# A change to a kernel

A Trainium2 kernel in Tile. Each change is traced through the code before it is run; then its result is given, and at the end why.

## The inputs

From the reference program:

~~~python
D_MODEL = 4096
BATCH = 1
SEQ = 256
DEPTH = 1
MIX_WIDTH = D_MODEL
CONV_WIDTH = MIX_WIDTH // 2
ATTN_WIDTH = MIX_WIDTH - CONV_WIDTH
HEAD_DIM = 128
N_Q_HEADS = ATTN_WIDTH // HEAD_DIM
N_KV_HEADS = max(1, N_Q_HEADS // 4)
GQA_GROUP = N_Q_HEADS // N_KV_HEADS
KV_WIDTH = N_KV_HEADS * HEAD_DIM
WINDOW = 128
BLOCK = 128
DN_ALPHA = (2.0 * DEPTH) ** 0.25
DN_BETA = (8.0 * DEPTH) ** -0.25
LN_EPS = 1e-5
NEG_INF = -1e30
OFF_CB = 0
OFF_CC = OFF_CB + CONV_WIDTH
OFF_CH = OFF_CC + CONV_WIDTH
OFF_CZ = OFF_CH + CONV_WIDTH
OFF_Q = OFF_CZ + CONV_WIDTH
OFF_K = OFF_Q + ATTN_WIDTH
OFF_V = OFF_K + KV_WIDTH
OFF_AZ = OFF_V + KV_WIDTH
PROJ_WIDTH = OFF_AZ + ATTN_WIDTH
kernel_name = "hybrid_shortconv_swa_deepnorm_encoder"
_drawn_inputs = setup_inputs
def setup_inputs(seed: int = 0) -> dict:
    key = jax.random.key(seed)
    ks = jax.random.split(key, 10)
    x = jax.random.normal(ks[0], (BATCH, SEQ, D_MODEL), jnp.float32)
    emb_ln_g = 1.0 + 0.02 * jax.random.normal(ks[1], (D_MODEL,), jnp.float32)
    emb_ln_b = 0.02 * jax.random.normal(ks[2], (D_MODEL,), jnp.float32)
    col_scale = (jnp.ones((PROJ_WIDTH,), jnp.float32)
                 .at[OFF_CH:OFF_CZ].set(DN_BETA)
                 .at[OFF_V:OFF_AZ].set(DN_BETA))
    w_in = (jax.random.normal(ks[3], (DEPTH, D_MODEL, PROJ_WIDTH), jnp.float32)
            * (D_MODEL ** -0.5) * col_scale)
    conv_w = jax.random.normal(ks[4], (DEPTH, 3, CONV_WIDTH), jnp.float32) * (3.0 ** -0.5)
    sink = 0.5 * jax.random.normal(ks[5], (DEPTH, N_Q_HEADS), jnp.float32)
    w_out = (jax.random.normal(ks[6], (DEPTH, MIX_WIDTH, D_MODEL), jnp.float32)
             * (MIX_WIDTH ** -0.5) * DN_BETA)
    ln_g = 1.0 + 0.02 * jax.random.normal(ks[7], (DEPTH, D_MODEL), jnp.float32)
    ln_b = 0.02 * jax.random.normal(ks[8], (DEPTH, D_MODEL), jnp.float32)
    return {"x": x, "emb_ln_g": emb_ln_g, "emb_ln_b": emb_ln_b, "w_in": w_in,
            "conv_w": conv_w, "sink": sink, "w_out": w_out, "ln_g": ln_g, "ln_b": ln_b}
def setup_inputs(seed=0):
    import zlib
    import numpy as np
    out = dict(_drawn_inputs(seed))
    spreads = {}
    factors = {'emb_ln_g': 2.707, 'emb_ln_b': 2.752, 'sink': 64.0, 'ln_g': 7.968, 'ln_b': 7.991}
    for name, (base, spread) in spreads.items():
        noise = np.random.default_rng([zlib.crc32(name.encode()), seed]).standard_normal(out[name].shape)
        drawn = base * np.exp(spread * noise) if base else spread * noise
        out[name] = __import__('jax').numpy.asarray(drawn.astype(out[name].dtype))
    for name, factor in factors.items():
        out[name] = (out[name] * factor).astype(out[name].dtype)
    return out
~~~

## The kernel

This version passes the check below.

~~~python
import math
from contextlib import ExitStack
import concourse.bass as bass
import concourse.tile as tile
from concourse import mybir
from concourse._compat import with_exitstack
F32 = mybir.dt.float32
F32R = mybir.dt.float32r
AF = mybir.ActivationFunctionType
ALU = mybir.AluOpType
AX = mybir.AxisListType
P = 128
D = 4096
S = 256
KT = D // P
HEADS = 16
GROUP = 4
CONV_T = 16
WINDOW = 128
LN_EPS = 1e-5
ALPHA = 2.0 ** 0.25
NEG = -1e32
HK = KT // 2
PIECE = HK * P
CHUNKS = [512] * 7 + [256] * 2
Y_ORDER = list(range(16, 32)) + list(range(16))
C_CB, C_CC, C_CH, C_CZ, C_Q, C_K, C_V, C_AZ = 0, 4, 8, 12, 16, 20, 21, 22
NG = HEADS // GROUP
W = 512
PK = PIECE // W
NPC = KT // PK
IN_ORDER = [C_K, C_V]
for _g in range(NG):
    IN_ORDER += [C_AZ + _g, C_Q + _g]
for _c in range(NG):
    IN_ORDER += [C_CC + _c, C_CH + _c, C_CZ + _c, C_CB + _c]
HW = W // 2
HT = S // 2
NP = 7
NP1 = 4
PAIRS = [0, 0, NP1] + [NP] * (len(IN_ORDER) - 3)
ORDERS = {0: "s" * 8, NP1: "sssSSsSsSs", NP: "sSShSsSSsSSs"}
OUT = 100
OP = 4
OUT_ORDERS = ["s" * 8] * 2 + ["sSsSsSsSss"] * 4 + ["s" * 8, "", ""]
N_W = 3
def units(ci):
    q, p, us = -(-2 * PAIRS[ci] // PK), 0, []
    for u in ORDERS[PAIRS[ci]]:
        if u == "s":
            us.append(("in", ci, q))
            q += 1
        elif u == "h":
            us.append(("half", ci, PAIRS[ci]))
        else:
            us.append(("pair", ci, p))
            p += 1
    assert q == NPC and p == PAIRS[ci]
    return us
def out_units(n):
    if CHUNKS[n] < W:
        return [("out", OUT + n, q) for q in range(KT * CHUNKS[n] // PIECE)]
    q, p, us = 2 * npairs(OUT + n) // PK, 0, []
    for u in OUT_ORDERS[n]:
        if u == "s":
            us.append(("out", OUT + n, q))
            q += 1
        else:
            us.append(("opair", OUT + n, p))
            p += 1
    assert q == NPC
    return us
def npairs(ci):
    return PAIRS[ci] if ci < OUT else OUT_ORDERS[ci - OUT].count("S")
IN_STEPS = [u for ci in range(len(IN_ORDER)) for u in units(ci)]
IN_PIECES = [u[1:] for u in IN_STEPS if u[0] == "in"]
N_IN = len(IN_STEPS)
OUT_STEPS = [u for n in range(len(CHUNKS)) for u in out_units(n)]
ALL_PAIRS = [u[1:] for u in IN_STEPS + OUT_STEPS if u[0] in ("pair", "half", "opair")]
OUT_PIECES = [u[1:] for u in OUT_STEPS if u[0] == "out"]
@with_exitstack
def encoder_kernel(ctx: ExitStack, tc: tile.TileContext, x, emb_g, emb_b, wi, ws, conv_w, sink, wo, ln_g, ln_b, out):
    nc = tc.nc
    PSUM = bass.MemoryType.PSUM
    const = ctx.enter_context(tc.tile_pool(name="const", bufs=1))
    wpool = ctx.enter_context(tc.tile_pool(name="wpool", bufs=3))
    small = ctx.enter_context(tc.tile_pool(name="small", bufs=4))
    ps_acc = ctx.enter_context(tc.tile_pool(name="ps_acc", bufs=4, space=PSUM))
    pps = ExitStack()
    ps_att = pps.enter_context(tc.tile_pool(name="ps_att", bufs=4, space=PSUM))
    ps_p = None
    dram = ctx.enter_context(tc.tile_pool(name="dram", bufs=1, space=bass.MemoryType.DRAM))
    yd = [dram.tile([P, GROUP, S], F32, name=f"yd{q}") for q in range(NPC - 1)]
    ctx.enter_context(tc.manual_schedule())
    steps = IN_STEPS + OUT_STEPS
    chunks = []
    for n, w in enumerate(CHUNKS):
        chunks.append((sum(CHUNKS[:n]), w, PIECE // w, steps.index(out_units(n)[0])))
    is_pair = lambda j: steps[j][0] in ("pair", "opair")
    raw, wh, wl = {}, {}, {}
    psc = pw = pc = R = None
    extra = []
    user = {}
    in_R = [(steps.index(("opair", OUT + 4, OP - 1)) + 1, "R0"), (steps.index(("opair", OUT + 4, OP - 1)) + 1, "R1"),
            (steps.index(("out", OUT + 6, NPC - 1)), "R2")]
    def w_bufs(j):
        bs = [(wpool, f"w{k}") for k in range(N_W)] + (extra if j < N_IN else [])
        if j >= N_IN and R is not None:
            late = j > in_R[0][0]
            bs += [(None, name) for last, name in in_R if j <= last and late == (name == "R2")]
        last_user = lambda b: max(u for c, u in user.items() if c == b or b[1] == "R2" and c[0] is None) if (
            b in user or b[1] == "R2") else -1
        return min((last_user(b), k) for k, b in enumerate(bs)), bs
    def load(j, to=None):
        kind, a, b = steps[j]
        if to is None:
            (_, k), bs = w_bufs(j)
            pool, name = bs[k]
            user[bs[k]] = j
            if pool is None:
                to = raw[j] = {"R0": R[:, 0, D // 2:D], "R1": R[:, 1, D // 2:D], "R2": R[:, :, 3 * D // 4:D]}[name]
            else:
                to = raw[j] = pool.tile([P, PIECE], F32, name=name, bufs=1)
        src = {"in": (wi, IN_PIECES), "out": (wo, OUT_PIECES)}.get(kind, (ws, ALL_PAIRS))
        src = src[0][src[1].index((a, b))]
        if len(to.shape) == 3:
            if is_pair(j):
                nc.sync.dma_start(out=to[:, 0, :], in_=src)
            else:
                nc.sync.dma_start(out=to, in_=src.rearrange("p (i n) -> p i n", i=2))
        else:
            nc.sync.dma_start(out=to[:, 0:src.shape[1]], in_=src)
    def loads(j):
        nonlocal nxt
        while nxt < len(steps) and nxt <= j + 7:
            (u, _), bs = w_bufs(nxt)
            if u > j + (2 if len(bs) > N_W else 3):
                break
            load(nxt)
            nxt += 1
    def sums(j):
        if j >= len(steps) or not is_pair(j):
            return
        if len(raw[j].shape) == 3:
            r0, r1 = (raw[j][:, i, :].rearrange("p (b w) -> p b w", w=HW) for i in range(2))
            r = lambda k: (r1 if k >= 4 else r0)[:, k % 4, :]
            s01 = r1[:, 0:2, :]
            b12, b22 = r0[:, 0:1, :], r0[:, 1:3, :]
        else:
            t = raw[j].rearrange("p (b w) -> p b w", w=HW)
            r = lambda k: t[:, k, :]
            s01, b12, b22 = t[:, 4:6, :], t[:, 0:1, :], t[:, 1:3, :]
        nc.vector.tensor_tensor(s01, b22, b12.to_broadcast([P, 2, HW]), op=ALU.add)
        nc.vector.tensor_tensor(r(6), r(5), r(1), op=ALU.add)
        nc.vector.tensor_tensor(r(7), r(6), r(3), op=ALU.add)
    def part(j, t):
        if len(raw[j].shape) == 3:
            return t if len(t.shape) == 3 else t.rearrange("p (i n) -> p i n", i=2)
        return t[:, HW:] if is_pair(j) else t[:, 0:4 * HW] if steps[j][0] == "half" else t
    def half_tile(j, name):
        if j < len(steps) - 1:
            return wpool.tile([P, PIECE], F32R, name=name)
        (_, k), bs = w_bufs(j)
        user[bs[k]] = j
        return bs[k][0].tile([P, PIECE], F32R, name=bs[k][1], bufs=1)
    def split_hi(j):
        wh[j] = half_tile(j, "whi")
        nc.scalar.activation(part(j, wh[j]), part(j, raw[j]), AF.Copy)
    def split_lo(j):
        wl[j] = half_tile(j, "wlo")
        nc.vector.tensor_tensor(part(j, wl[j]), part(j, raw[j]), part(j, wh[j]).bitcast(F32), op=ALU.subtract)
        raw.pop(j)
    def split(j):
        if j < len(steps):
            split_hi(j)
            split_lo(j)
    ident = const.tile([P, P], F32, name="ident")
    nc.gpsimd.memset(ident, 1.0)
    nc.gpsimd.affine_select(ident, ident, pattern=[[1, P]], base=0, channel_multiplier=-1,
                            compare_op=ALU.is_equal, fill=0.0)
    cw = const.tile([P, CONV_T, 3], F32, name="cw")
    sk = const.tile([P, HEADS], F32, name="sk")
    xT = const.tile([P, KT, 2 * S], F32R, name="xT")
    musd = const.tile([P, 2, 4], F32, name="musd")
    eps_t = const.tile([P, 1], F32, name="eps_t")
    nc.vector.memset(eps_t, LN_EPS)
    acc = {}
    def mm(j):
        _, ci, q = steps[j]
        hi, lo = wh.pop(j), wl.pop(j)
        first = j == 0 or steps[j - 1][1] != ci
        last = j == N_IN - 1 or steps[j + 1][1] != ci
        pk, k0 = (2, 2 * q) if steps[j][0] == "half" else (PK, q * PK)
        for k in range(pk):
            kt = k0 + k
            for i in range(2):
                if first and k == 0:
                    acc[ci, i] = ps_acc.tile([P, W], F32, name="acc")
                a = acc[ci, i]
                xh, xl = xT[:, kt, i * P:(i + 1) * P], xT[:, kt, S + i * P:S + (i + 1) * P]
                hk, lk = hi[:, k * W:(k + 1) * W], lo[:, k * W:(k + 1) * W]
                nc.tensor.matmul(a, xh, hk, start=(first and k == 0), stop=False)
                nc.tensor.matmul(a, xh, lk, start=False, stop=False)
                nc.tensor.matmul(a, xl, hk, start=False, stop=(last and k == PK - 1))
    pacc, SC = {}, None
    def mm_pair(j):
        _, ci, p = steps[j]
        hi, lo = (t.pop(j).rearrange("p (b w) -> p b w", w=HW) for t in (wh, wl))
        last = p == npairs(ci) - 1
        if p == 0:
            for k in range(2):
                pacc[ci, k] = ps_p.tile([P, 2, HW], F32, name="pacc")
        a, b = 2 * p, 2 * p + 1
        x = lambda kt, i: (xT[:, kt, i * HT:(i + 1) * HT], xT[:, kt, (2 + i) * HT:(3 + i) * HT])
        sc = lambda n: (SC[p][:, 0, n, :], SC[p][:, 1, n, :])
        p0, p1, c0, c1 = pacc[ci, 0], pacc[ci, 1], acc[ci, 0], acc[ci, 1]
        for (ah, al), w, o, opens, closes in (
                (x(a, 0), 2, p0[:, 0, :], True, False), (x(b, 0), 3, c0[:, 0:HW], False, False),
                (sc(2), 1, c0[:, HW:W], False, False), (x(b, 1), 7, c1[:, 0:HW], False, False),
                (sc(0), 5, p1[:, 1, :], True, False), (x(a, 1) if ci < OUT else sc(3), 6, p0[:, 1, :], False, True),
                (sc(1), 4, p1[:, 0, :], False, True)):
            nc.tensor.matmul(o, ah, hi[:, w, :], start=(opens and p == 0), stop=False)
            nc.tensor.matmul(o, ah, lo[:, w, :], start=False, stop=False)
            nc.tensor.matmul(o, al, hi[:, w, :], start=False, stop=(closes and last))
    def small_chain(i, dst):
        v = small.tile([P, 1], F32, name="v", bufs=1)
        y = small.tile([P, 1], F32, name="y0", bufs=1)
        t = small.tile([P, 1], F32, name="t", bufs=1)
        nc.scalar.activation(y, dst[:, i, 1:2], AF.Abs_reciprocal_sqrt, bias=eps_t)
        nc.vector.tensor_scalar(v, dst[:, i, 1:2], LN_EPS, -0.5, op0=ALU.add, op1=ALU.mult)
        nc.vector.scalar_tensor_tensor(t, y, v, y, op0=ALU.mult, op1=ALU.mult)
        nc.vector.scalar_tensor_tensor(dst[:, i, 2:3], t, 1.5, y, op0=ALU.add, op1=ALU.mult)
        nc.vector.scalar_tensor_tensor(dst[:, i, 3:4], dst[:, i, 0:1], -1.0, dst[:, i, 2:3], op0=ALU.mult, op1=ALU.mult)
    with tc.tile_pool(name="pro", bufs=1) as pro:
        warm = small.tile([P, 1], F32, name="sd", bufs=1)
        nc.scalar.activation(warm, eps_t, AF.Abs_reciprocal_sqrt)
        xs = [pro.tile([P, D], F32, name=f"x{i}") for i in range(2)]
        hT = pro.tile([P, KT, S], F32, name="hT")
        g_c = pro.tile([P, KT], F32, name="g_c")
        b_c = pro.tile([P, KT], F32, name="b_c")
        def x_load(i, *cols):
            for c0, c1 in zip(cols, cols[1:]):
                nc.sync.dma_start(out=xs[i][:, c0:c1], in_=x[i * P:(i + 1) * P, c0:c1])
        def first_load(h):
            sl = slice(h * PIECE // 2, (h + 1) * PIECE // 2)
            nc.sync.dma_start(out=first[1][:, sl], in_=wi[IN_PIECES.index(steps[1][1:])][:, sl])
        first = [wpool.tile([P, PIECE], F32, name=f"first{j}", tag="whi") for j in range(2)]
        x_load(0, 0, 1024, 2048, 3072, 3584, 3840, 4096)
        nc.sync.dma_start(out=g_c, in_=emb_g)
        nc.sync.dma_start(out=b_c, in_=emb_b)
        load(0, first[0])
        x_load(1, 0, 1024, 2048)
        first_load(0)
        x_load(1, 2048, 3072, 4096)
        first_load(1)
        for j in range(2, 4):
            load(j)
        nc.sync.dma_start(out=cw, in_=conv_w)
        nc.sync.dma_start(out=sk, in_=bass.AP(tensor=sink.tensor, offset=sink.offset, ap=[[0, P], [1, HEADS]]))
        for j in range(4, 2 + N_W):
            load(j)
        NQ = KT // 4
        S_PARTS = [c * 512 for c in range(NQ)] + [D - 256, D]
        st = [pro.tile([P, NQ + 1, 6], F32, name=f"st{i}") for i in range(2)]
        def stats(i, c):
            nc.vector.bn_stats(st[i][:, c, :], xs[i][:, S_PARTS[c]:S_PARTS[c + 1]])
        def stats_end(i):
            nc.vector.bn_aggr(musd[:, i, 0:2], st[i])
            small_chain(i, musd)
        def norm(i, q):
            sl = slice(q * 512, (q + 1) * 512)
            nc.vector.tensor_scalar(xs[i][:, sl], xs[i][:, sl], musd[:, i, 0:1], musd[:, i, 2:3],
                                    op0=ALU.subtract, op1=ALU.mult)
        def transp(i, q, pool, name):
            pt = pool.tile([P, 4, P], F32, name=name)
            for k in range(4):
                kt = q * 4 + k
                nc.tensor.transpose(pt[:, k, :], xs[i][:, kt * P:(kt + 1) * P], ident)
            return pt
        def turned1(i, q, pt):
            for k in range(4):
                kt = q * 4 + k
                nc.scalar.activation(hT[:, kt, i * P:(i + 1) * P], pt[:, k, :], AF.Identity, scale=g_c[:, kt:kt + 1],
                                     bias=b_c[:, kt:kt + 1])
        pair = {}
        def transp2(q, tiles=(0, 1)):
            for half in range(2):
                if tiles[0] == 0:
                    pair[q, half] = ps_att.tile([P, 2, S], F32, name="att")
                for k in range(2):
                    kt = q * 4 + half * 2 + k
                    for i in tiles:
                        nc.tensor.transpose(pair[q, half][:, k, i * P:(i + 1) * P], xs[i][:, kt * P:(kt + 1) * P],
                                            ident)
        def turned2(q):
            for half in range(2):
                pt = pair.pop((q, half))
                for k in range(2):
                    kt = q * 4 + half * 2 + k
                    nc.scalar.activation(hT[:, kt, :], pt[:, k, :], AF.Identity, scale=g_c[:, kt:kt + 1],
                                         bias=b_c[:, kt:kt + 1])
        for i in range(2):
            acc[0, i] = ps_acc.tile([P, W], F32, name="acc")
        def first_mm(q, i, k0=0, k1=PK):
            for k in range(k0, k1):
                kt = q * PK + k
                nc.tensor.matmul(acc[0, i], hT[:, kt, i * P:(i + 1) * P], first[q][:, k * W:(k + 1) * W],
                                 start=(kt == 0), stop=False)
        def x_split(q):
            sl = slice(q * 4, q * 4 + 4)
            nc.vector.tensor_copy(xT[:, sl, 0:S], hT[:, sl, :])
            nc.vector.tensor_tensor(xT[:, sl, S:2 * S], hT[:, sl, :], xT[:, sl, 0:S].bitcast(F32), op=ALU.subtract)
        for c in range(NQ + 1):
            stats(0, c)
        stats_end(0)
        wu = ps_att.tile([P, 512], F32, name="att")
        for _ in range(2):
            nc.tensor.matmul(wu, ident, xs[0][:, 3072:3584], start=True, stop=True)
        t0 = []
        for q in range(2):
            norm(0, q)
            t0.append(transp(0, q, ps_att, "att"))
        for q in range(2):
            turned1(0, q, t0[q])
        first_mm(0, 0)
        first_mm(1, 0, 0, 2)
        for q in range(2, NQ):
            norm(0, q)
        for c in range(NQ + 1):
            stats(1, c)
        transp2(2, (0,))
        transp2(3, (0,))
        first_mm(1, 0, 2, 4)
        stats_end(1)
        for q in range(NQ):
            norm(1, q)
        t1 = [transp(1, q, ps_acc, "acc") for q in range(2)]
        transp2(2, (1,))
        turned1(1, 0, t1[0])
        split_hi(2)
        first_mm(0, 1)
        transp2(3, (1,))
        turned1(1, 1, t1[1])
        first_mm(1, 1)
        turned2(2)
        split_lo(2)
        load(5)
        x_split(2)
        turned2(3)
        x_split(3)
        split(3)
        load(6)
        transp2(4)
        mm(2)
        turned2(4)
        x_split(4)
        split(4)
        load(7)
        transp2(5)
        mm(3)
        turned2(5)
        x_split(5)
        split(5)
        load(8)
        transp2(6)
        mm(4)
        turned2(6)
        x_split(6)
        split(6)
        load(9)
        transp2(7)
        mm(5)
        turned2(7)
        x_split(7)
        split(7)
        load(10)
        mm(6)
        split(8)
        load(11)
        x_split(0)
        split(9)
        load(12)
        x_split(1)
    n_pro = 7
    ph, phs = ExitStack(), ExitStack()
    psc = ctx.enter_context(tc.tile_pool(name="psc", bufs=1))
    sc_tiles = [psc.tile([P, n, 2, 3, HT], F32R, name=name) for n, name in ((NP - 2, "SC"), (2, "SC2"))]
    SC = [sc_tiles[p // (NP - 2)][:, p % (NP - 2), :, :, :] for p in range(NP)]
    pw = phs.enter_context(tc.tile_pool(name="pw", bufs=1))
    extra.append((pw, "w6"))
    pa = ph.enter_context(tc.tile_pool(name="pa", bufs=1))
    tab = pa.tile([P, 2, S], F32, name="tab")
    pps.close()
    ps_att = pps.enter_context(tc.tile_pool(name="ps_att2", bufs=2, space=PSUM))
    ps_p = pps.enter_context(tc.tile_pool(name="ps_p", bufs=2, space=PSUM))
    def build_tab():
        ti = pa.tile([P, 2, S], F32, name="ti", tag="s")
        nc.gpsimd.iota(ti, pattern=[[-P, 2], [1, S]], base=0, channel_multiplier=-1,
                       allow_small_or_imprecise_dtypes=True)
        tf = pa.tile([P, 2, S], F32, name="tf", tag="p", bufs=2)
        nc.vector.tensor_scalar(tf, ti, -1.0, None, op0=ALU.mult)
        nc.vector.tensor_tensor(tf, tf, ti, op=ALU.max)
        nc.vector.tensor_scalar(ti, tf, float(WINDOW), NEG, op0=ALU.is_gt, op1=ALU.mult)
        nc.vector.tensor_tensor(tab, ti, tf, op=ALU.subtract)
    def turned(t):
        return [turned_bank(t, b) for b in range(2)]
    def turned_bank(t, b):
        ps = ps_att.tile([P, 2, S], F32, name="att")
        for c in range(2):
            for i in range(2):
                nc.tensor.transpose(ps[:, c, i * P:(i + 1) * P], t[:, i, (2 * b + c) * P:(2 * b + c + 1) * P], ident)
        return ps
    def halves(hi, lo, src):
        nc.scalar.activation(hi, src, AF.Copy)
        nc.vector.tensor_tensor(lo, src, hi.bitcast(F32), op=ALU.subtract)
    st_ = {}
    kT = pa.tile([P, 2, 2, S], F32R, name="kT")
    v = pa.tile([P, 2, 2, 2, P], F32R, name="v")
    kd = dram.tile([P, 2, 2, S], F32, name="kd")
    vd = dram.tile([P, 2, 2, 2, P], F32, name="vd")
    def end_k(ci, g):
        t = st_["k"] = pa.tile([P, 2, W], F32, name="k", tag="z")
        for i in range(2):
            nc.scalar.activation(t[:, i, :], acc.pop((ci, i)), AF.Copy)
    def k_turn(g):
        late = pa.tile([P, 2, 2, S], F32R, name="klate", tag="pT")
        for t, ps in zip((kT, late), turned(st_.pop("k"))):
            halves(t[:, :, 0, :], t[:, :, 1, :], ps)
        nc.sync.dma_start(out=kd, in_=late.bitcast(F32))
    def end_v(ci, g):
        late = pa.tile([P, 2, 2, 2, P], F32R, name="vlate", tag="qhl")
        for i in range(2):
            ps = acc.pop((ci, i)).rearrange("p (a n) -> p a n", a=4)
            halves(v[:, :, i, 0, :], v[:, :, i, 1, :], ps[:, 0:2, :])
            halves(late[:, :, i, 0, :], late[:, :, i, 1, :], ps[:, 2:4, :])
        nc.sync.dma_start(out=vd, in_=late.bitcast(F32))
    def k_load(g):
        nc.sync.dma_start(out=kT[:, g, :, :].bitcast(F32), in_=kd[:, g, :, :])
    def v_load(g):
        nc.sync.dma_start(out=v[:, g, :, :, :].bitcast(F32), in_=vd[:, g, :, :, :])
    def end_z(ci, g):
        st_["z"] = whole(ci)
    def z_act():
        nc.scalar.activation(st_["z"], st_["z"], AF.Silu)
    def z_tr(g, b):
        if b == 0:
            st_["zT", g] = pa.tile([P, GROUP, S], F32, name="zT", bufs=2)
        nc.scalar.activation(st_["zT", g][:, 2 * b:2 * b + 2, :], turned_bank(st_["z"], b), AF.Copy)
    def end_q(ci, g):
        st_["q"] = whole(ci)
    def q_tr(b):
        ps = st_["qps"] = turned_bank(st_["q"], b)
        q = st_["qhl"] = pa.tile([P, 2, 2, S], F32R, name="qhl")
        nc.scalar.activation(q[:, 0, :, :], ps, AF.Copy, scale=P ** -0.5)
    def q_lo(b):
        q = st_["qhl"]
        nc.vector.scalar_tensor_tensor(q[:, 1, :, :], st_.pop("qps"), P ** -0.5, q[:, 0, :, :].bitcast(F32),
                                       op0=ALU.mult, op1=ALU.subtract)
    def scores(h):
        g, a = h // GROUP % 2, h % 2
        q = st_["qhl"]
        s_ps = st_["s", h] = ps_att.tile([P, 2, S], F32, name="att")
        for b in range(2):
            o = s_ps[:, b, :]
            qh, ql = q[:, 0, a, b * P:(b + 1) * P], q[:, 1, a, b * P:(b + 1) * P]
            nc.tensor.matmul(o, qh, kT[:, g, 0, :], start=True, stop=False)
            nc.tensor.matmul(o, qh, kT[:, g, 1, :], start=False, stop=False)
            nc.tensor.matmul(o, ql, kT[:, g, 0, :], start=False, stop=True)
    def s_add(h):
        slope = 2.0 ** (-8.0 * (h + 1) / HEADS)
        s = pa.tile([P, 2, S], F32, name="s")
        nc.vector.scalar_tensor_tensor(s, tab, slope, st_.pop(("s", h)), op0=ALU.mult, op1=ALU.add)
        m = small.tile([P, 2], F32, name="m")
        nc.vector.tensor_reduce(m, s, axis=AX.X, op=ALU.max)
        nm = small.tile([P, 2], F32, name="nm")
        nc.vector.tensor_scalar(nm, m, sk[:, h:h + 1], -1.0, op0=ALU.max, op1=ALU.mult)
        st_["sm", h] = s, nm
    def exps(h):
        s, nm = st_.pop(("sm", h))
        p = pa.tile([P, 2, S], F32, name="p", bufs=2)
        den = small.tile([P, 2], F32, name="den")
        es = small.tile([P, 2], F32, name="es")
        for b in range(2):
            nc.scalar.activation(p[:, b, :], s[:, b, :], AF.Exp, bias=nm[:, b:b + 1], accum_out=den[:, b:b + 1])
        nc.scalar.activation(es, nm, AF.Exp, bias=sk[:, h:h + 1])
        st_["p", h] = p, den, es
    def recip(h):
        p, den, es = st_.pop(("p", h))
        nc.vector.tensor_tensor(den, den, es, op=ALU.add)
        rd = small.tile([P, 2], F32, name="rd")
        nc.vector.reciprocal(rd, den)
        st_["p", h] = p, rd
    def norms(h):
        p, rd = st_["p", h]
        for b in range(2):
            nc.scalar.activation(p[:, b, :], p[:, b, :], AF.Identity, scale=rd[:, b:b + 1])
    def p_tr(h):
        p = st_.pop(("p", h))[0]
        t_ps = ps_att.tile([P, 2, S], F32, name="att")
        for kb in range(2):
            for b in range(2):
                nc.tensor.transpose(t_ps[:, kb, b * P:(b + 1) * P], p[:, b, kb * P:(kb + 1) * P], ident)
        t = pa.tile([P, 2, 2, S], F32R, name="pT")
        nc.scalar.activation(t[:, 0, :, :], t_ps, AF.Copy)
        st_["pT", h] = t, t_ps
    def p_lo(h):
        t, t_ps = st_["pT", h]
        nc.vector.tensor_tensor(t[:, 1, :, :], t_ps, t[:, 0, :, :].bitcast(F32), op=ALU.subtract)
    def pv(h):
        t, g = st_.pop(("pT", h))[0], h // GROUP % 2
        o_ps = st_["o", h] = ps_att.tile([P, S], F32, name="att")
        for kb in range(2):
            vh, vl = v[:, g, kb, 0, :], v[:, g, kb, 1, :]
            nc.tensor.matmul(o_ps, vh, t[:, 0, kb, :], start=(kb == 0), stop=False)
            nc.tensor.matmul(o_ps, vh, t[:, 1, kb, :], start=False, stop=False)
            nc.tensor.matmul(o_ps, vl, t[:, 0, kb, :], start=False, stop=(kb == 1))
    def out_z(h):
        y = st_["zT", h // GROUP][:, h % GROUP, :]
        nc.vector.tensor_tensor(y, st_.pop(("o", h)), y, op=ALU.mult)
        nc.sync.dma_start(out=yd[h // GROUP][:, h % GROUP, :], in_=y)
    def head(n, *steps):
        return [(t, f, n) for t, f in zip(steps, (scores, s_add, exps, recip, norms, p_tr, p_lo, pv, out_z))]
    SPREAD = [(4, q_tr, 0), (6, q_lo, 0), (10, q_tr, 1), (11, q_lo, 1)] + head(0, 8, 9, 9, 10, 10, 13, 15, 18, 19) + head(
        1, 9, 10, 10, 11, 12, 17, 18, 20, 21) + head(2, 13, 16, 16, 18, 18, 23, 24, 26, 27) + head(
        3, 21, 22, 22, 23, 23, 26, 28, 30, 31)
    def open_pc():
        nonlocal pc
        ph.close()
        pc = ph.enter_context(tc.tile_pool(name="pc", bufs=1))
        extra.extend([(pc, "w7"), (pc, "w8")])
    def x_sums(p, t):
        x = xT[:, 2 * p:2 * p + 2, :]
        xf = t[:, 0:2 * S].rearrange("p (k t) -> p k t", k=2)
        nc.vector.tensor_tensor(xf, x[:, :, 0:S].bitcast(F32), x[:, :, S:2 * S].bitcast(F32), op=ALU.add)
        a11, a12, a21, a22 = (xf[:, k, i * HT:(i + 1) * HT] for i in range(2) for k in range(2))
        s = t[:, 2 * S:4 * S].rearrange("p (k t) -> p k t", k=4)
        for k, o0, o1, op in ((0, a21, a22, ALU.subtract), (3, s[:, 0, :], a11, ALU.subtract),
                              (1, a11, a21, ALU.subtract), (2, a12, s[:, 3, :], ALU.add)):
            nc.vector.tensor_tensor(s[:, k, :], o0, o1, op=op)
        if SC[p].shape[2] == 4:
            return halves(SC[p][:, 0, :, :], SC[p][:, 1, :, :], s)
        halves(SC[p][:, 0, :, :], SC[p][:, 1, :, :], s[:, 0:3, :])
        halves(x[:, 0, HT:2 * HT], x[:, 0, 3 * HT:4 * HT], s[:, 3, :])
    def sum_tile(ci):
        if ci >= OUT:
            return R[:, :, (ci - OUT) * W:(ci - OUT + 1) * W]
        kind = IN_ORDER[ci]
        if kind >= C_AZ:
            return pa.tile([P, 2, W], F32, name="z")
        if kind >= C_Q:
            return pa.tile([P, 2, W], F32, name="q")
        name = "ug" if kind < C_CC or C_CH <= kind < C_CZ else "tm"
        if pc is not None:
            return pc.tile([P, 2, W], F32, name=name)
        if name == "tm":
            st_["cu"] = pw.tile([P, 2, 2, W], F32, name="w6", bufs=1)
        return st_["cu"][:, 1 if name == "ug" else 0, :, :]
    def pair_copy(ci):
        e = st_["e", ci] = sum_tile(ci)
        nc.scalar.activation(e[:, 0, 0:HW], pacc[ci, 0][:, 0, :], AF.Copy)
    def pair_sums(ci):
        e = st_["e", ci]
        p0, p1 = (pacc.pop((ci, k)) for k in range(2))
        u = e[:, 1, 0:HW]
        nc.vector.tensor_tensor(u, e[:, 0, 0:HW], p0[:, 1, :], op=ALU.add)
        nc.vector.tensor_tensor(e[:, 0, HW:W], p1[:, 1, :], u, op=ALU.subtract)
        nc.vector.tensor_tensor(u, u, p1[:, 0, :], op=ALU.add)
        nc.vector.tensor_tensor(e[:, 1, HW:W], p1[:, 1, :], u, op=ALU.subtract)
    def whole(ci):
        t = st_.pop(("e", ci))
        for i in range(2):
            nc.vector.tensor_tensor(t[:, i, :], acc.pop((ci, i)), t[:, i, :], op=ALU.add)
        return t
    def product(key, other):
        u = st_[key]
        nc.vector.tensor_tensor(u, u, st_[other], op=ALU.mult)
    def end_cc(ci, c):
        st_["c"] = whole(ci)
    def end_ch(ci, c):
        st_["u"] = whole(ci)
    def conv_tr(c, b):
        if b == 0:
            st_["t"] = [pc.tile([P, 2, S], F32, name=f"t{k}") for k in range(2)]
        ps = st_["ps", b] = turned_bank(st_["u"], b)
        for a in range(2):
            k = 4 * c + 2 * b + a
            nc.scalar.activation(st_["t"][b][:, a, :], ps[:, a, :], AF.Identity, scale=cw[:, k, 1:2])
    def conv_mul(c, b):
        ps = st_.pop(("ps", b))
        for a in range(2):
            k, d, u = 4 * c + 2 * b + a, st_["t"][b][:, a, :], ps[:, a, :]
            nc.vector.scalar_tensor_tensor(d[:, 1:S], u[:, 0:S - 1], cw[:, k, 0:1], d[:, 1:S],
                                           op0=ALU.mult, op1=ALU.add)
            nc.vector.scalar_tensor_tensor(d[:, 0:S - 1], u[:, 1:S], cw[:, k, 2:3], d[:, 0:S - 1],
                                           op0=ALU.mult, op1=ALU.add)
    def end_cz(ci, c):
        st_["s"] = whole(ci)
    def s_act():
        nc.scalar.activation(st_["s"], st_["s"], AF.Silu)
    def end_cb(ci, c):
        st_["g"] = whole(ci)
    def gate_tr(c, b):
        st_["ps", b] = turned_bank(st_["g"], b)
    def gate_mul(c, b):
        y = st_["t"][b]
        nc.vector.tensor_tensor(y, st_.pop(("ps", b)), y, op=ALU.mult)
        if c < NG - 1:
            nc.sync.dma_start(out=yd[NG + c][:, 2 * b:2 * b + 2, :], in_=y)
    def y_load(q):
        t = st_["y", q] = pc.tile([P, GROUP, S], F32, name="yl", bufs=3)
        nc.sync.dma_start(out=t, in_=yd[q])
    def y_parts(q):
        d = xT[:, 4 * q:4 * q + 4, :]
        if q < NPC - 1:
            return [(d[:, :, 0:S], d[:, :, S:2 * S], st_["y", q])]
        return [(d[:, k:k + 2, 0:S], d[:, k:k + 2, S:2 * S], st_["t"][k // 2]) for k in (0, 2)]
    def y_hi(q):
        for hi, _, y in y_parts(q):
            nc.scalar.activation(hi, y, AF.Copy)
    def y_lo(q):
        for hi, lo, y in y_parts(q):
            nc.vector.tensor_tensor(lo, y, hi.bitcast(F32), op=ALU.subtract)
    X_SUMS = [NPC + 2 + k for k in range(NP1)] + [2 * NPC + k for k in (1, 4, 6)]
    build_tab()
    later = {}
    def at(j, fn, *a):
        later.setdefault(j, []).append((fn, a))
    ENDS = [(C_AZ, end_z), (C_V, end_v), (C_K, end_k), (C_Q, end_q), (C_CZ, end_cz), (C_CH, end_ch), (C_CC, end_cc),
            (C_CB, end_cb)]
    def chunk_end(j, ci):
        c0, fn = next((c, f) for c, f in ENDS if IN_ORDER[ci] >= c)
        g = IN_ORDER[ci] - c0
        fn(ci, g)
        if fn is end_k:
            at(j + 1, k_turn, g)
        if fn is end_cz:
            at(j + 4, s_act)
        if fn is end_z:
            at(j + 4, z_act)
            for b in range(2):
                at(j + 10 + 2 * b, z_tr, g, b) if g else at(j + 6 + b, z_tr, g, b)
        if fn is end_q:
            h = g * GROUP
            for t, f, a in SPREAD:
                at(j + t, f, a if f in (q_tr, q_lo) else h + a)
            if g < 2:
                at(j + 22, k_load, g)
                at(j + 31, v_load, g)
        if fn in (end_ch, end_cb):
            key, other, tr, mul = ("u", "c", conv_tr, conv_mul) if fn is end_ch else ("g", "s", gate_tr, gate_mul)
            last = ci == len(IN_ORDER) - 1
            if last:
                product(key, other)
            else:
                at(j + 4, product, key, other)
            for t, f, b in ((2, tr, 0), (2, tr, 1), (3, mul, 0), (3, mul, 1)) if last else (
                    (8, tr, 0), (9, tr, 1), (10, mul, 0), (11, mul, 1)) if ci == c_ch0 else (
                            (6, tr, 0), (7, tr, 1), (9, mul, 0), (10, mul, 1)):
                at(j + t, f, g, b)
    c_ch0 = IN_ORDER.index(C_CH)
    nxt = n_pro + 6
    last0 = N_IN - len(ORDERS[PAIRS[-1]])
    for t, f, q in ((3, y_load, 0), (5, y_hi, 0), (6, y_lo, 0), (6, y_load, 1), (7, y_hi, 1), (8, y_lo, 1), (8, y_load, 2),
                    (9, y_load, 3), (10, y_hi, 2), (10, y_load, 4), (12, y_lo, 2), (12, y_hi, 3), (12, y_load, 5),
                    (13, y_lo, 3), (13, y_hi, 4), (13, y_load, 6), (14, y_lo, 4), (14, y_hi, 5), (15, y_lo, 5),
                    (15, y_hi, 6), (16, y_lo, 6), (16, y_hi, 7), (17, y_lo, 7)):
        at(last0 + t, f, q)
    z0 = next(j for j, u in enumerate(steps) if u[1] == c_ch0 + 1)
    for j in range(n_pro, N_IN):
        kind, ci, q = steps[j]
        if j == z0 - 18:
            extra.clear()
        if j == z0 + 10:
            extra.insert(0, (pw, "w6"))
        mm_pair(j) if kind == "pair" else mm(j)
        split_hi(j + 3)
        for fn, a in later.pop(j, []):
            fn(*a)
        if kind == "pair" and q == PAIRS[ci] - 1:
            pair_copy(ci)
            at(j + 1, pair_sums, ci)
        if j in X_SUMS:
            x_sums(X_SUMS.index(j), pa.tile([P, 4 * S], F32, name="xs", tag="zT", bufs=2))
        if steps[j + 1][1] != ci or j == N_IN - 1:
            if ci == c_ch0:
                at(j + 9, open_pc)
            if PAIRS[ci]:
                at(j + (4 if j < N_IN - 1 else 1), chunk_end, j + 1, ci)
            else:
                chunk_end(j, ci)
        loads(j)
        sums(j + 4)
        split_lo(j + 3)
    ncs = len(chunks)
    res = {}
    p2 = st2 = ms2 = rows = t5 = lhs5 = None
    RB = [(0, 0), (0, 1), (0, 2), (32, 0), (32, 1), (32, 2), (64, 0), (64, 1)]
    def bcast(src, a, n):
        return bass.AP(tensor=src.tensor, offset=src.offset + a, ap=[[0, P], [1, n]])
    emb_gr, emb_br = ctx_rows["g"], ctx_rows["b"]
    def open_p2():
        nonlocal p2, R, st2, ms2, rows, t5, lhs5
        ph.close()
        phs.close()
        p2 = ctx.enter_context(tc.tile_pool(name="p2", bufs=1))
        R = p2.tile([P, 2, D], F32, name="R")
        st2 = [p2.tile([P, ncs, 6], F32, name=f"s2{i}") for i in range(2)]
        ms2 = p2.tile([P, 2, 4], F32, name="ms2")
        rows = p2.tile([P, 3 * W], F32R, name="rows")
        t5 = p2.tile([P, 2, 3, 32], F32, name="t5")
        nc.vector.memset(t5, 0.0)
        nc.vector.memset(t5[:, :, :, 3:5], 1.0)
        lhs5 = p2.tile([P, 2, P], F32R, name="lhs5")
    lnw = {}
    first_cols, zt = [], []
    def rows_load():
        for k, src in enumerate((ln_g, ln_b)):
            w = lnw[k] = R[0:KT, k, 3 * W:3 * W + P]
            nc.sync.dma_start(out=w, in_=src.rearrange("(a b) -> a b", b=P))
    def rows_split():
        for k, (slots_h, slot_l) in enumerate((((0, 1), 2), ((3,), 4))):
            w, hl = lnw[k], R[0:KT, k, 3 * W + P:3 * W + 3 * P].bitcast(F32R).rearrange("p (a b) -> p a b", a=2)
            nc.vector.tensor_copy(hl[:, 0, :], w)
            nc.vector.tensor_tensor(hl[:, 1, :], w, hl[:, 0, :].bitcast(F32), op=ALU.subtract)
            for b, a0, n in ((0, 0, 12), (32, 12, 12), (64, 24, 8)):
                for r, h in [(r, 0) for r in slots_h] + [(slot_l, 1)]:
                    nc.sync.dma_start(out=rows[b + r:b + r + 1, 0:n * P].bitcast(F32), in_=hl[a0:a0 + n, h, :].bitcast(F32))
    def res_load(n):
        if n >= ncs:
            return
        c0, w, _, _ = chunks[n]
        if n < ncs - 1:
            gb = p2.tile([P, 3, w], F32, name="gb")
        if n < ncs - 2:
            xc = psc.tile([P, 2, w], F32, name="xc", tag="SC2")
        elif n == ncs - 2:
            zt.append(psc.tile([P, 8 * W], F32, name="z", tag="SC"))
            xc = zt[0][:, 6 * W:6 * W + 2 * w].rearrange("p (a b) -> p a b", a=2)
        else:
            z = zt[0]
            gb = z[:, 0:3 * w].rearrange("p (a b) -> p a b", a=3)
            xc = z[:, 3 * w:5 * w].rearrange("p (a b) -> p a b", a=2)
            g1, b1, t1 = (z[:, 5 * w + k * W:5 * w + (k + 1) * W] for k in range(3))
            first_cols.extend((g1, b1, t1, z[:, 5 * w + 3 * W:5 * w + 3 * W + P]))
            nc.sync.dma_start(out=g1, in_=bcast(ln_g, 0, W))
            nc.sync.dma_start(out=b1, in_=bcast(ln_b, 0, W))
        nc.sync.dma_start(out=gb[:, 0, :], in_=bcast(emb_gr, c0, w))
        nc.sync.dma_start(out=gb[:, 1, :], in_=bcast(emb_br, c0, w))
        nc.sync.dma_start(out=gb[:, 2, :], in_=bcast(ln_g, c0, w))
        for i in range(2):
            nc.sync.dma_start(out=xc[:, i, :], in_=x[i * P:(i + 1) * P, c0:c0 + w])
        res[n] = gb, xc
    def residual(n):
        gb, xc = res[n]
        for i in range(2):
            nc.vector.scalar_tensor_tensor(xc[:, i, :], xc[:, i, :], musd[:, i, 0:1], gb[:, 0, :],
                                           op0=ALU.subtract, op1=ALU.mult)
            nc.vector.scalar_tensor_tensor(xc[:, i, :], xc[:, i, :], musd[:, i, 2:3], gb[:, 1, :],
                                           op0=ALU.mult, op1=ALU.add)
    def mm_out(j, n, halves, k0=0, k1=None):
        c0, w, pk, j0 = chunks[n]
        ci, q = steps[j][1:]
        hi, lo = wh[j], wl[j]
        for k in range(k0, k1 or pk):
            s = q * pk + k
            first, last = j == j0 and k == 0, s == KT - 1
            for i in halves:
                if first:
                    acc[ci, i] = ps_acc.tile([P, 512], F32, name="acc")[:, 0:w]
                o = acc[ci, i]
                yh, yl = xT[:, s, i * P:(i + 1) * P], xT[:, s, S + i * P:S + (i + 1) * P]
                hk, lk = hi[:, k * w:(k + 1) * w], lo[:, k * w:(k + 1) * w]
                nc.tensor.matmul(o, yh, hk, start=first, stop=False)
                nc.tensor.matmul(o, yh, lk, start=False, stop=False)
                nc.tensor.matmul(o, yl, hk, start=False, stop=last)
    def plus_res(n):
        c0, w, _, _ = chunks[n]
        e = st_.pop(("e", OUT + n))
        for i in range(2):
            nc.vector.scalar_tensor_tensor(e[:, i, :], res[n][1][:, i, :], ALPHA, e[:, i, :], op0=ALU.mult, op1=ALU.add)
    def end_out(n, i):
        c0, w, _, _ = chunks[n]
        r = R[:, i, c0:c0 + w]
        a = acc.pop((OUT + n, i))
        if npairs(OUT + n):
            nc.vector.tensor_tensor(r, a, r, op=ALU.add)
        else:
            nc.vector.scalar_tensor_tensor(r, res[n][1][:, i, :], ALPHA, a, op0=ALU.mult, op1=ALU.add)
        nc.vector.bn_stats(st2[i][:, n, :], r)
        return r
    def end_out2(n, i, r):
        nc.vector.tensor_tensor(r, r, res[n][0][:, 2, :], op=ALU.mult)
    def finish_lhs(n, i):
        r = end_out(n, i)
        nc.vector.bn_aggr(ms2[:, i, 0:2], st2[i])
        small_chain(i, ms2)
        if i:
            nc.scalar.activation(first_cols[3], ident, AF.Copy, scale=ms2[:, i, 2:3])
        ch = small.tile([P, 1], F32R, name="ch", bufs=1)
        c = ms2[:, i, 3:4]
        nc.vector.tensor_copy(ch, c)
        b = ch.bitcast(F32).to_broadcast([P, 3])
        nc.vector.tensor_tensor(t5[:, i, :, 1], c.to_broadcast([P, 3]), b, op=ALU.subtract)
        nc.vector.tensor_copy(t5[:, i, :, 0], b)
        nc.vector.tensor_copy(t5[:, i, :, 2], b)
        return r
    def finish_tr(i):
        tp = ps_att.tile([P, P], F32, name="att")
        nc.tensor.transpose(tp[0:96, :], t5[:, i, :, :].rearrange("p a b -> p (a b)"), ident)
        nc.scalar.activation(lhs5[0:69, i, :], tp[0:69, :], AF.Copy)
    def store_out(i, c, eng=None, a=0, b=W):
        sl = slice(c * W + a, c * W + b)
        (eng or (nc.scalar if c % 2 else nc.sync)).dma_start(out=out[i * P:(i + 1) * P, sl], in_=R[:, i, sl])
    def finish_first(i):
        w = HW if i else W
        for a in range(0, W, w):
            sl = slice(a, a + w)
            g, b, t = (v[:, sl] for v in first_cols[:3])
            nc.vector.scalar_tensor_tensor(t, g, ms2[:, i, 3:4], b, op0=ALU.mult, op1=ALU.add)
            nc.vector.scalar_tensor_tensor(R[:, i, sl], R[:, i, sl], ms2[:, i, 2:3], t, op0=ALU.mult, op1=ALU.add)
            store_out(i, 0, nc.sync, a, a + w)
    def finish_sh(i, c, sh, start=True):
        b, k = RB[c]
        nc.tensor.matmul(sh, lhs5[b:b + 5, i, :], rows[b:b + 5, k * W:(k + 1) * W], start=start, stop=True)
    def finish_out(i, cs):
        for c in cs:
            sl = slice(c * W, (c + 1) * W)
            sh = (ps_att if c % 2 else ps_p).tile([P, 512], F32, name="att" if c % 2 else "pacc")
            finish_sh(i, c, sh)
            nc.vector.scalar_tensor_tensor(R[:, i, sl], R[:, i, sl], ms2[:, i, 2:3], sh, op0=ALU.mult, op1=ALU.add)
            store_out(i, c, nc.sync if i else None)
    def finish_turned(i, c):
        o = ps_acc.tile([P, W], F32, name="acc")
        sl = slice(c * W, (c + 1) * W)
        nc.tensor.matmul(o, first_cols[3], R[:, i, sl], start=True, stop=False)
        finish_sh(i, c, o, False)
        nc.scalar.activation(R[:, i, sl], o, AF.Copy)
        store_out(i, c, nc.scalar)
    def y_sums(k):
        nonlocal SC
        if k == 0:
            t = psc.tile([P, OP, 2, 4, HT], F32R, name="SCy", tag="SC")
            SC = [t[:, p, :, :, :] for p in range(OP)]
        x_sums(k, R[:, 0, 2 * W:4 * W])
    for k in range(OP):
        at(chunks[1][3] + 1 + k, y_sums, k)
    ends = []
    for n, (c0, w, pk, j0) in enumerate(chunks):
        us = out_units(n)
        np_ = sum(u[0] == "opair" for u in us)
        for t, (kind, _, q) in enumerate(us):
            j = j0 + t
            if kind == "opair":
                mm_pair(j)
            else:
                mm_out(j, n, (0,) if n == ncs - 1 else (0, 1))
            if j + 3 < len(steps):
                split_hi(j + 3)
            for fn, a in later.pop(j, []):
                fn(*a)
            if kind == "opair" and q == np_ - 1:
                pair_copy(OUT + n)
                at(j + 1, pair_sums, OUT + n)
                at(j + 1, plus_res, n)
            if j == N_IN + 5:
                open_p2()
            loads(j)
            if j == N_IN + 5:
                res_load(0)
            sums(j + 4)
            if j + 3 < len(steps):
                split_lo(j + 3)
            if t == 0 and n:
                for a in ends:
                    end_out2(*a)
                ends = []
                if n < ncs - 1:
                    res_load(n)
            if t == (0 if n == ncs - 1 else 2 if n == ncs - 2 else 4 if n else 7):
                residual(n)
            if n == 2 and t == 4:
                rows_load()
            if n == 2 and t == 8:
                rows_split()
                nc.scalar.activation(small.tile([P, 1], F32, name="sd", bufs=1), eps_t, AF.Abs_reciprocal_sqrt)
            if n == ncs - 2 and t == 1:
                res_load(ncs - 1)
        if n < ncs - 1:
            ends = [(n, i, end_out(n, i)) for i in range(2)]
    assert not later
    last_mm = chunks[-1][3]
    n = ncs - 1
    r0 = finish_lhs(n, 0)
    mm_out(last_mm, n, (1,))
    mm_out(last_mm + 1, n, (1,))
    finish_tr(0)
    end_out2(n, 0, r0)
    finish_first(0)
    mm_out(last_mm + 2, n, (1,), 0, 2)
    finish_out(0, range(1, 4))
    mm_out(last_mm + 2, n, (1,), 2, 8)
    mm_out(last_mm + 3, n, (1,), 0, 1)
    finish_out(0, range(4, 8))
    mm_out(last_mm + 3, n, (1,), 1, 8)
    warm = ps_p.tile([P, W], F32, name="pacc")
    for _ in range(14):
        nc.tensor.matmul(warm[:, 0:P], ident, ident, start=True, stop=True)
    r1 = finish_lhs(n, 1)
    finish_tr(1)
    finish_first(1)
    finish_out(1, (1, 5))
    finish_turned(1, 2)
    finish_out(1, (6,))
    finish_turned(1, 3)
    end_out2(n, 1, r1)
    finish_out(1, (7,))
    finish_turned(1, 4)
    pps.close()
ctx_rows = {}
_OUTS = [((S, D), 'float32')]
def kernel(**inputs):
    import numpy as _np
    import concourse.bacc as _bacc
    import concourse.tile as _tile
    from concourse import mybir as _mybir
    from concourse.bass_utils import run_bass_kernel_spmd as _run
    a = {k: _np.asarray(v) for k, v in inputs.items()}
    col = lambda v: _np.ascontiguousarray(v.reshape(KT, P).T)
    w_in = a["w_in"].reshape(KT, P, len(IN_ORDER), W)[:, :, IN_ORDER]
    wi = _np.stack([w_in[q * PK:(q + 1) * PK, :, ci].transpose(1, 0, 2).reshape(P, PIECE) for ci, q in IN_PIECES])
    w_o = a["w_out"].reshape(KT, P, D)[Y_ORDER]
    cuts = _np.cumsum([0] + CHUNKS)
    w_o = [w_o[:, :, c0:c1] for c0, c1 in zip(cuts[:-1], cuts[1:])]
    wo = _np.stack([w_o[c - OUT].reshape(-1, PIECE // CHUNKS[c - OUT], P, CHUNKS[c - OUT])[q].transpose(1, 0, 2)
                    .reshape(P, PIECE) for c, q in OUT_PIECES])
    w_of = lambda ci: w_in[:, :, ci] if ci < OUT else w_o[ci - OUT]
    blocks = lambda half: ((0, 0), (0, 1), (1, 0), (1, 1)) if half else ((0, 1), (1, 1), (0, 0), (1, 0))
    ws = _np.stack([_np.stack([w_of(ci)[2 * p + k, :, h * HW:(h + 1) * HW] for k, h in blocks(p == npairs(ci))],
                              axis=1).reshape(P, 4 * HW) for ci, p in ALL_PAIRS])
    arrays = {
        "x": _np.ascontiguousarray(a["x"].reshape(S, D)),
        "emb_g": col(a["emb_ln_g"]),
        "emb_b": col(a["emb_ln_b"]),
        "wi": wi,
        "ws": ws,
        "conv_w": _np.ascontiguousarray(a["conv_w"].reshape(3, CONV_T, P).transpose(2, 1, 0)),
        "sink": _np.ascontiguousarray(a["sink"].reshape(HEADS)),
        "wo": wo,
        "ln_g": _np.ascontiguousarray(a["ln_g"].reshape(D)),
        "ln_b": _np.ascontiguousarray(a["ln_b"].reshape(D)),
        "emb_g_row": _np.ascontiguousarray(a["emb_ln_g"].reshape(D)),
        "emb_b_row": _np.ascontiguousarray(a["emb_ln_b"].reshape(D)),
    }
    nc = _bacc.Bacc("TRN2", target_bir_lowering=False, num_devices=1)
    ap = {}
    for k, v in arrays.items():
        ap[k] = nc.dram_tensor(f"in_{k}", v.shape, _mybir.dt.from_np(v.dtype), kind="ExternalInput").ap()
    o = nc.dram_tensor("out_0", (S, D), _mybir.dt.float32, kind="ExternalOutput").ap()
    ctx_rows["g"], ctx_rows["b"] = ap["emb_g_row"], ap["emb_b_row"]
    with _tile.TileContext(nc) as tc:
        encoder_kernel(tc, ap["x"], ap["emb_g"], ap["emb_b"], ap["wi"], ap["ws"], ap["conv_w"], ap["sink"], ap["wo"],
                       ap["ln_g"], ap["ln_b"], o)
    r = _run(nc, [{f"in_{k}": v for k, v in arrays.items()}], core_ids=[0])
    return r.results[0]["out_0"].reshape(1, S, D)
~~~

## The check

Each version is built for the chip and then run in the instruction-level simulator with its race detector on. The run must end, and the outputs must be finite and agree with the reference within bounds. A version can fail by a data race, a semaphore race, a deadlock, NaN or inf, wrong values, a read of memory that it has not written, or a refusal by the build. The simulator fills memory that was never written with NaN and refuses most reads of bytes that still belong to an earlier tile. Tile gives a tile its slot at its first write; tiles of one tag take their slots in the order in which the code first writes them, while other ready work may be reordered; a deadlock over slots is found when the kernel is built.

## Change 1, to the kernel above

~~~diff
--- before.py
+++ after.py
@@ -520,8 +520,8 @@
         nc.sync.dma_start(out=yd[h // GROUP][:, h % GROUP, :], in_=y)
     def head(n, *steps):
         return [(t, f, n) for t, f in zip(steps, (scores, s_add, exps, recip, norms, p_tr, p_lo, pv, out_z))]
-    SPREAD = [(4, q_tr, 0), (6, q_lo, 0), (10, q_tr, 1), (11, q_lo, 1)] + head(0, 8, 9, 9, 10, 10, 13, 15, 18, 19) + head(
-        1, 9, 10, 10, 11, 12, 17, 18, 20, 21) + head(2, 13, 16, 16, 18, 18, 23, 24, 26, 27) + head(
+    SPREAD = [(5, q_tr, 0), (6, q_lo, 0), (10, q_tr, 1), (11, q_lo, 1)] + head(0, 8, 9, 9, 10, 10, 13, 15, 19, 20) + head(
+        1, 9, 10, 10, 11, 12, 17, 18, 20, 21) + head(2, 13, 18, 18, 19, 20, 23, 24, 26, 27) + head(
         3, 21, 22, 22, 23, 23, 26, 28, 30, 31)
     def open_pc():
         nonlocal pc
@@ -636,7 +636,7 @@
         if fn is end_cz:
             at(j + 4, s_act)
         if fn is end_z:
-            at(j + 4, z_act)
+            at(j + 5, z_act)
             for b in range(2):
                 at(j + 10 + 2 * b, z_tr, g, b) if g else at(j + 6 + b, z_tr, g, b)
         if fn is end_q:
@@ -652,10 +652,10 @@
             if last:
                 product(key, other)
             else:
-                at(j + 4, product, key, other)
+                at(j + (6 if ci == c_ch0 else 4), product, key, other)
             for t, f, b in ((2, tr, 0), (2, tr, 1), (3, mul, 0), (3, mul, 1)) if last else (
-                    (8, tr, 0), (9, tr, 1), (10, mul, 0), (11, mul, 1)) if ci == c_ch0 else (
-                            (6, tr, 0), (7, tr, 1), (9, mul, 0), (10, mul, 1)):
+                    (8, tr, 0), (9, tr, 1), (9, mul, 0), (10, mul, 1)) if ci == c_ch0 else (
+                            (5, tr, 0), (6, tr, 1), (7, mul, 0), (9, mul, 1)):
                 at(j + t, f, g, b)
     c_ch0 = IN_ORDER.index(C_CH)
     nxt = n_pro + 6
~~~

### Trace

1. Hunks in order.
   - SPREAD: q_tr(0) 4→5; head 0 pv/out_z 18/19→19/20; head 2 s_add/exps/recip/norms 16/16/18/18→18/18/19/20. Touches tags "qhl", "s", "p", "pT" in `pa` and the two "att" PSUM slots.
   - end_z: z_act J+4→J+5, tile "z".
   - conv/gate: the c_ch0 product 4→6, its conv_mul calls 10/11→9/10; other chunks' tr/mul 6,7,9,10→5,6,7,9. Touches "w6", "ug", "t0"/"t1", "att".

2. Can any callback be registered too late? `chunk_end` runs at J+3 (J is the next chunk's first step), after `later.pop(J+3)`. Every new offset is at least 5, or 4 where unchanged, so none is lost.

3. q_tr(0) at J+5: end_q wrote "q" at J+3, and q_lo(0) at J+6 precedes scores(0) at J+8. The previous group's last qhl reader is scores(3) at its J+21, which is J-3 here. Closed by those numbers.

4. z_act at J+5: for g=0, z_tr follows at J+6 and J+7; for other groups at J+10 and J+12. `at(j + 5, z_act)` still lands before every transpose.

5. Conv and gate. For c_ch0 the product at 6 precedes conv_tr at 8, and "w6" returns to the weights at z0+10, after conv_tr at 9. `open_pc` at J+8 is registered before chunk_end's entries and follows out_z(3), which is at Q3's J+31 = J_ch+7. At J+9 the order is conv_tr(1), conv_mul(0): two "att" tiles. The other chunks but the last have product 4, tr 5 and 6, mul 7 and 9, again two tiles. This part holds.

6. "s" and "p": head 2's s_add at 18 comes after exps(1) at 10 and before s_add(3) at 22. "p" has `bufs=2`: exps(2) at 18 reuses head 0's slot, last read at 13. recip 19, norms 20 and p_tr(2) 23 remain ordered.

7. "pT" comes from `pa`, `bufs=1`. p_tr(0) writes it at 13 and pv(0) reads it, now at 19. p_tr(1) at 17 issues `nc.scalar.activation(t[:, 0, :, :], t_ps, AF.Copy)` into a new "pT", so that ACT write must wait for pv(0) on TensorE. Before the change the wait was also forward, to step 18. It is harmless only if pv(0) can start without anything queued behind that ACT write or its dependents.

8. What does pv(0) need? Its weights-side predecessors mm(J+18) and mm(J+19) use halves split at steps 15 and 16, ahead of the blocked ACT write. It also needs an "att" slot, of which there are two (`ps_att2`, `bufs=2`). Allocations by first write:
   - step 13: p_tr(0) takes t_ps0, then scores(2) takes s2;
   - step 15: p_lo(0) frees t_ps0;
   - step 17: p_tr(1) takes that slot as t_ps1;
   - step 19: pv(0) wants o0, while s2 and t_ps1 hold the slots.

9. Who frees them? t_ps1 is freed by p_lo(1), s2 by s_add(2), both VectorE at step 18. SPREAD lists head 1 before head 2, and `later[18]` keeps append order, so p_lo(1) is queued before s_add(2). The Trainium skill's TensorE page gives ACT and DVE strict FIFO queues, and `tc.manual_schedule()` is entered for the whole body.

10. p_lo(1) reads `t[:, 0, :, :]`, the ACT copy of step 7. The chain is:
   - VectorE p_lo(1) waits for the ACT write to the new "pT";
   - that write waits for pv(0), the last reader of the old "pT";
   - pv(0) waits for an "att" slot;
   - both slots wait for p_lo(1), or for s_add(2) behind it.
   This is closed. Could s_add(2) go first? Only if VectorE work were reordered, which the manual schedule speaks against, though its implementation is not printed.

11. With the old numbers, s_add(2) stood at 16, ahead of p_lo(1). s2's slot was therefore free when pv(0) came at 18, and pv(0) released "pT" for the ACT copy. That accounts for the passing version and locates the fault in the pair of moves. The first group meets it already, with Q0's J.

12. Later "att" demands: out_z(0) then pv(1) at 20, out_z(1) then scores(3) at 21, z_tr at 22, p_tr(2) at 23, z_tr at 24, pv(2) with p_tr(3) at 26. At the next group's 5 and 6, q_tr(0) holds one slot and pv(3) takes the other. Two at most.

13. Weighing: the gate, conv and z moves hold. The cycle over the single "pT" slot and two "att" slots is certain under the written per-engine order, and slot deadlocks are found at the build, before any value exists. Forecast: a deadlock at p_tr(1)/p_lo(1)/pv(0) of the first query group.

Verdict before the run: it deadlocks (chance of passing: 7 in 100).

### Result

The version deadlocked.

~~~text
DeadlockException: Deadlock detected!
Tile pT_2210 (needed by I-2211, InstActivation from kernel.py::504) is waiting for a slot of tag 'pT' (without tag= or offset=, a tile's tag is its name) of pool 'pa' (bufs=1); all of that tag's slots are held by pT_2085.
Tile att_2286 (needed by I-2287, InstMatmult from kernel.py::514) is waiting for a slot of tag 'att' (without tag= or offset=, a tile's tag is its name) of pool 'ps_att2' (bufs=2); all of that tag's slots are held by att_2087, att_2205.
Tile w0_2296 (needed by I-2297, InstDMACopy from kernel.py::132) is waiting for a slot of tag 'w0' (without tag= or offset=, a tile's tag is its name) of pool 'wpool' (bufs=1); all of that tag's slots are held by w0_2145.
If the tiles on a line above must be live at the same time, raise bufs= for their tag or give some of them another tag.
  line 960, in kernel: with _tile.TileContext(nc) as tc:
~~~

## Trying a fix

Steps 9 and 10 found this cycle: `pT_2210` is p_tr(1)'s copy target behind `pT_2085`, and `att_2286` is pv(0)'s tile behind `att_2087` and `att_2205`. A repair must queue s_add(2) on VectorE ahead of p_lo(1); `w0_2296` likely only follows.

~~~diff
--- before.py
+++ after.py
@@ -522,5 +522,5 @@
         return [(t, f, n) for t, f in zip(steps, (scores, s_add, exps, recip, norms, p_tr, p_lo, pv, out_z))]
     SPREAD = [(5, q_tr, 0), (6, q_lo, 0), (10, q_tr, 1), (11, q_lo, 1)] + head(0, 8, 9, 9, 10, 10, 13, 15, 19, 20) + head(
-        1, 9, 10, 10, 11, 12, 17, 18, 20, 21) + head(2, 13, 18, 18, 19, 20, 23, 24, 26, 27) + head(
+        1, 9, 10, 10, 11, 12, 17, 18, 20, 21) + head(2, 13, 17, 18, 19, 20, 23, 24, 26, 27) + head(
         3, 21, 22, 22, 23, 23, 26, 28, 30, 31)
     def open_pc():
~~~

With s_add(2) at 17, VectorE frees the scores slot before p_lo(1) blocks at 18. Then pv(0) at 19 takes that slot, releases "pT", and the ACT copy and p_lo(1) follow. mm(J+19) was split at step 16, so it is not behind the block. exps(2) and z_act sit behind the ACT copy, but pv(0) needs neither. Later demands for "att" stay at two. The risk left is a second deadlock hidden in the moved conv, gate or z calls. Chance of passing: 91 in 100.

The patched version passed the check.

The run confirms that the deadlock is gone with s_add(2) at 17; the patched version was not run on a chip. The patch cures the fault for the check and gives up one of the two steps by which that call was delayed. "A repair must queue s_add(2) on VectorE ahead of p_lo(1)" is too strong: by the code, pv(0) and out_z(0) placed ahead of p_tr(1), with s_add(2) left behind p_lo(1), would also do.

## Why change 1 failed

The deciding rule is that an instruction which frees a slot must not stand, in its engine's FIFO order, behind one that waits for that slot's next taker. The order comes from `SPREAD` and `later`, the slots from `bufs=2` and from the one-slot `"pT"` tag. Before the change `s_add(2)` at 16 came ahead of `p_tr(1)` at 17 and `p_lo(1)` at 18.

On a chip. The build stops while the instructions are being ordered, so no program exists and nothing reaches a chip.

The trace in hindsight. The forecast was right. Steps 8 to 10 decided it, and they hold.

Step 11 is false in "locates the fault in the pair of moves", if the pair is `pv(0)` and `s_add(2)`. By the code, moving `s_add(2)` from 16 to 18 is enough: with `pv(0)` left at 18 the same ring closes. The patched version keeps `pv(0)` at 19 and passes, so that move was not the fault. The change with `pv(0)` put back to 18 was not run.

Step 10 left open whether VectorE work might be reordered under `tc.manual_schedule()`, whose implementation is not printed. The build's refusal settles that no such escape was taken here.

To carry over. When a software-pipelined schedule moves a consumer that frees a slot, list every holder of that tag at each later first write, and check that at least one holder can be freed by instructions that do not wait for that same write, neither themselves nor through anything ahead of them on their engine.
